# A change to a kernel

A Trainium2 kernel in raw Bass. Each change is traced through the code before it is run; then its result is given, and at the end why.

## The inputs

From the reference program:

~~~python
D_MODEL = 1024
BATCH = 1
SEQ = 512
DEPTH = 2
CHUNK = 64
PLE_DIM = 256
D_FF = 2816
RW_HEADS = 8
RW_HEAD_DIM = 64
RW_WIDTH = RW_HEADS * RW_HEAD_DIM
RW_CHUNK = CHUNK
RW_DECAY_LORA = 64
RW_AAA_LORA = 64
RW_GATE_LORA = 160
RW_GN_EPS = 64e-5
SB_HEADS = 4
SB_HEAD_DIM = 128
SB_WIDTH = SB_HEADS * SB_HEAD_DIM
SB_BLOCK = 128
HG_HEADS = 4
HG_EXPAND = 128
HG_HEAD_V = 128
HG_FWIDTH = HG_HEADS * HG_EXPAND
HG_VWIDTH = HG_HEADS * HG_HEAD_V
HG_CHUNK = 16
HG_EPS = 1e-5
N_BRANCH = 3
LN_EPS = 1e-5
ALPHA = (2 * DEPTH) ** 0.25
BETA = (8 * DEPTH) ** -0.25
RW_SPLITS = [RW_WIDTH, RW_WIDTH, RW_WIDTH, RW_DECAY_LORA, RW_AAA_LORA, RW_GATE_LORA]
RW_COLS = sum(RW_SPLITS)
SB_COLS = 3 * SB_WIDTH
HG_SPLITS = [HG_FWIDTH, HG_FWIDTH, HG_VWIDTH, HG_VWIDTH]
HG_COLS = sum(HG_SPLITS)
GATE_COLS = N_BRANCH * D_MODEL
IN_SPLITS = [RW_COLS, SB_COLS, HG_COLS, GATE_COLS]
IN_COLS = sum(IN_SPLITS)
kernel_name = "hybrid_rwkv7_stickbreak_hgrn2_macaron_deepnorm"
~~~

The reference program's inputs, by name, type and shape:

~~~text
x: float32 [1, 512, 1024]
p: float32 [2, 1, 512, 256]
ln_g: float32 [2, 4, 1024]
ln_b: float32 [2, 4, 1024]
ffn1_wg: float32 [2, 1024, 2816]
ffn1_wu: float32 [2, 1024, 2816]
ffn1_wd: float32 [2, 2816, 1024]
w_in: float32 [2, 1024, 8480]
rw_mu: float32 [2, 1824]
rw_w0: float32 [2, 512]
rw_w_up: float32 [2, 64, 512]
rw_a0: float32 [2, 512]
rw_a_up: float32 [2, 64, 512]
rw_g_up: float32 [2, 160, 512]
rw_k_k: float32 [2, 512]
rw_k_a: float32 [2, 512]
rw_r_k: float32 [2, 8, 64]
rw_gn_g: float32 [2, 512]
rw_gn_b: float32 [2, 512]
hg_lb_raw: float32 [2, 512]
hg_norm_g: float32 [2, 512]
w_br_rw: float32 [2, 512, 1024]
w_br_sb: float32 [2, 512, 1024]
w_br_hg: float32 [2, 512, 1024]
w_out: float32 [2, 1024, 1024]
ffn2_wg: float32 [2, 1024, 2816]
ffn2_wu: float32 [2, 1024, 2816]
ffn2_wd: float32 [2, 2816, 1024]
ple_gate: float32 [2, 1024, 1024]
ple_proj: float32 [2, 256, 1024]
~~~

## The kernel

This version passes the check below. Parts that the changes do not touch are left out, as marked.

~~~python
from contextlib import ExitStack
import numpy as np
import concourse.bass as bass
from concourse import mybir
F32 = mybir.dt.float32
F32R = mybir.dt.float32r
I32 = mybir.dt.int32
ALU = mybir.AluOpType
ACT = mybir.ActivationFunctionType
AX = mybir.AxisListType
P = 128
D = 1024
SEQ = 512
# ... lines 14 to 17 left out
NT = SEQ // P
# ... lines 19 to 23 left out
HALF = P // 2
HEAD = 64
NC = SEQ // HEAD
DECAY = float(np.exp(-0.5))
LOG_ZERO = -1e30
SS_SCALE = float(2.0 ** 20)
C_R, C_K, C_V, C_W, C_XG = 0, 512, 1024, 1536, 1664
C_SB = 1824
C_HG = C_SB + 1536
C_GATE = C_HG + 2048
K_ID, K_NTRI, K_NONE, K_ONES64, K_CAUSAL, K_RW, K_R64, K_HG = 0, 1, 2, 3, 4, 5, 6, 10
# ... lines 35 to 41 stand in the diff
FILL_LAST = {"pairs": 1, 2: 1, 3: 1, 4: 1, 5: 1, "last": 1, "solve": 1, "intra": 0, "chunk": (2, 5)}
FILL_PLACES = [FILL_MANY, FILL_MANY, FILL_FEW, FILL_LAST]
RAW_RING = 3
SPLIT_RING = 3
def constants():
    i = np.arange(P)[:, None]
    j = np.arange(P)[None, :]
    blocks = [i == j, -1.0 * (i >= j), -np.ones((P, P)), i // 64 == j // 64, i < j]
    pair = lambda late, early, h: (late // (2 * h) == early // (2 * h)) & (late // h % 2 == 1) & (early // h % 2 == 0)
    r, n = i % HEAD, np.arange(HEAD)[None, :]
# ... lines 52 to 58 stand in the diff
    def add(name, pieces, rows, widths):
        slots = []
        for s in range(rows // 256):
            slots.append([(w[s * 256:(s + 1) * 256, c:c + n].rearrange("(k p) n -> p k n", p=P), at, n)
                          for w, c, at, n in pieces])
        groups.append((name, slots, widths))
    four = [P] * 4
    for L in range(DEPTH):
        for f in range(2):
            wg, wu, wd = ((a["ffn1_wg"], a["ffn1_wu"], a["ffn1_wd"]), (a["ffn2_wg"], a["ffn2_wu"], a["ffn2_wd"]))[f]
            if f == 1:
                w_in = a["w_in"][L]
                def cols(name, c):
                    add(name, [(w_in, c, 0, 512)], D, four)
                for n in range(3):
                    cols(("sb", L, n), C_SB + 512 * n)
                for n in range(4):
                    cols(("hg", L, n), C_HG + 512 * n)
# ... lines 77 to 80 left out
                for half in range(2):
                    for br, (key, col) in enumerate((("w_br_sb", 1), ("w_br_hg", 2), ("w_br_rw", 0))):
                        cols(("gate", L, half, br), C_GATE + D * col + 512 * half)
# ... lines 84 to 94 left out
def build(nc, a, out, counts, banks_of):
    ctx = ExitStack()
    with ctx:
# ... lines 98 to 103 left out
        def step(name, *index, by=1):
            s = sem_of(name)
            reached[name] += by
            counts[(name, *index)] = reached[name]
            return s, by
        def after(name, *index):
            return sem_of(name), counts.get((name, *index), 1)
        def sb(stack, name, shape, dt=F32):
            return stack.enter_context(nc.sbuf_tensor(name, shape, dt))
        cons = sb(ctx, "cons", [P, N_CONST, P])
# ... lines 114 to 125 left out
        ps = [ctx.enter_context(nc.psum_tensor(f"ps{b}", [P, 512], F32)) for b in range(8)]
        def ident():
            return cons[:, K_ID, :]
# ... lines 129 to 142 left out
        with ExitStack() as own:
# ... lines 144 to 149 left out
            with ExitStack() as o1:
                hg_q = sb(o1, "hg_q", [P, 4, SEQ])
                hg_k = sb(o1, "hg_k", [P, 4, SEQ])
                hg_p = sb(o1, "hg_p", [P, 4, SEQ])
                hg_x = sb(o1, "hg_x", [P, 4, SEQ])
                hg_v = sb(o1, "hg_v", [P, NT, 512])
                hg_g = sb(o1, "hg_g", [P, NT, 512])
                hg_e = sb(o1, "hg_e", [P, 2, 1024])
                with ExitStack() as o2:
                    sb_q = sb(o2, "sb_q", [P, 4, SEQ])
                    sb_k = sb(o2, "sb_k", [P, 4, SEQ])
                    sb_v = sb(o2, "sb_v", [P, NT, 512])
                    sb_e = sb(o2, "sb_e", [P, 4, SEQ])
# ... lines 163 to 169 stand in the diff
                w_up = sb(o2, "w_up", [P, 512])
                g_up = sb(o2, "g_up", [P, 2, 512])
                gn_rows = sb(o2, "gn_rows", [P, 2, 512])
                rw_sw = sb(o2, "rw_sw", [P, SEQ])
                rw_a = sb(o2, "rw_a", [P, SEQ])
                rw_cs = sb(o2, "rw_cs", [P, SEQ])
                rw_e3 = sb(o2, "rw_e3", [P, SEQ])
                rw_e1 = sb(o2, "rw_e1", [P, SEQ])
# ... lines 178 to 217 left out
        def hg_decay(lev, which):
            buf = y_raw[:, 2, :, :].rearrange("p a n -> p (a n)") if lev % 2 else hg_e[:, :, :].rearrange("p a n -> p (a n)")
            return buf[:, 1024 * which:1024 * which + 1024]
        def hg_o_buf(t):
            return y_raw[:, 2, t, :]
        def hg_k_tok(t):
            return hg_K[:, t, :]
        def unit(hd):
# ... lines 226 to 231 stand in the diff
            return x.rearrange("p u (n two s) -> p u n two s", two=2, s=height)[:, :, :, which, :]
        def bank_units(b):
            return b[:, :].rearrange("p (u n) -> p u n", n=HEAD)
        def of_tiles(x, height, which):
            return x.rearrange("p t (n two s) -> p t n two s", two=2, s=height)[:, :, :, which, :]
        def bank_halves(b, height, which):
            return of_tiles(b[:, :].rearrange("p (t n) -> p t n", n=P), height, which)
        def core_banks_of(ft):
            return range(3, 8) if ft < 2 else range(4, 8)
        def rates_pe(pe, take, L, ft):
# ... lines 242 to 244 left out
            for name, rows, m in (("rww", slice(0, 64), "rw_sw"), ("rwa", slice(64, 128), "rw_a")):
                b = take((name, L, ft), (m, L, ft), core_banks_of(ft - 1))
                nc.tensor.matmul(b[:, :], w_up[rows, ft * P:(ft + 1) * P], lora_x[rows, 0, :], start=True,
                                 stop=True).then_inc(*step(f"{name}_done", L, ft))
        def key_norms_pe(pe, take, L, ft):
            pe.wait_ge(*after("rw_sq", L, ft))
            b = take(("rwss", L, ft), ("rw_ssmax", L, ft), core_banks_of(ft - 1))
            nc.tensor.matmul(b[:, :], cons[:, K_ONES64, :], rw_ss[:, :], start=True,
                             stop=True).then_inc(*step("rwss_done", L, ft))
        def output_gate_pe(pe, take, L, ft):
            b = take(("rwg", L, ft), ("rw_gated", L, ft), core_banks_of(ft + 1))
            for t in range(NT):
                nc.tensor.matmul(b[:, t * P:(t + 1) * P], lora_x[:, 1, t * P:(t + 1) * P], g_up[:, 0, ft * P:(ft + 1) * P],
                                 start=t == 0, stop=False, skip_group_check=True)
            for t in range(NT):
                ins = nc.tensor.matmul(b[:, t * P:(t + 1) * P], lora_x[0:32, 2, t * P:(t + 1) * P],
                                       g_up[0:32, 1, ft * P:(ft + 1) * P], start=False, stop=t == NT - 1, skip_group_check=True)
            ins.then_inc(*step("rwg_done", L, ft))
        def output_pe(pe, take, L, ft):
            pe.wait_ge(*after("rw_gated", L, ft))
            b = take(("rwo", L, ft), ("rw_yT", L, ft), core_banks_of(ft + 1))
            for t in range(NT):
                ins = nc.tensor.transpose(b[:, t * P:(t + 1) * P], yt[:, 0, t, :], ident())
            ins.then_inc(*step("rwo_done", L, ft))
        def rwkv_core_pe(pe, take_bank, used_last, advance, L, ft):
            fill = FILL_PLACES[ft]
            top = len(RX_LEVELS) - 1
            UNITS = [(hd, t) for t in range(NT) for hd in range(2)]
            def take(key, freed_by):
                return take_bank(key, freed_by, core_banks_of(ft))
            def unit_cols(hd, t):
                return slice(HEAD * (NT * hd + t), HEAD * (NT * hd + t) + HEAD)
            def token_major(i, src):
                b = take(("rwt", L, ft, i), ("rw_tok", L, ft, i))
                for t in range(NT):
                    ins = nc.tensor.transpose(b[:, t * P:(t + 1) * P], src(t), ident())
                ins.then_inc(*step("rwt_done", L, ft, i))
            def pairs(i, src):
                b = [take(("rwm", L, ft, i, hd), ("rw_mask", L, ft, i, hd)) for hd in range(2)]
                last = {}
                for t in range(NT):
                    for hd, cp in ((0, 0), (1, 1), (0, 1), (1, 0)):
                        c = t * P + HEAD * cp
                        last[hd] = nc.tensor.matmul(b[hd][unit(cp), t * P:(t + 1) * P].rearrange("p (a n) -> p a n", a=2),
                                                    src[unit(hd), c:c + HEAD], ar[unit(hd), t, :, unit(cp)], start=True, stop=True)
                for hd in range(2):
                    last[hd].then_inc(*step("rwm_done", L, ft, i, hd))
            def strips(lev):
                b = take(("rwx", L, ft, lev), ("rw_x", L, ft, lev) if lev else ("rw_inv", L, ft, 0))
# ... lines 294 to 298 left out
                for hd, t in UNITS:
                    for cp in range(2):
                        ins = nc.tensor.matmul(b[unit(cp), unit_cols(hd, t)], bm[unit(cp), hd, t, 0, :],
                                               ident()[unit(cp), unit(cp)] if lev == 0 else inv[unit(cp), NT * hd + t, :],
                                               start=True, stop=True)
                ins.then_inc(*step("rwx_done", L, ft, lev))
            def widen(lev):
                pe.wait_ge(*after("rw_x", L, ft, lev))
                pe.wait_ge(*after("rw_invT", L, ft, lev - 1))
                if lev < top:
                    b = take(("rwi", L, ft, lev), ("rw_inv", L, ft, lev))
                    for hd, t in UNITS:
                        for cp in range(2):
                            ins = nc.tensor.matmul(b[unit(cp), unit_cols(hd, t)], invT[unit(cp), NT * hd + t, :],
                                                   xl[unit(cp), NT * hd + t, :], start=True, stop=True)
                    ins.then_inc(*step("rwi_done", L, ft, lev))
                b = take(("rwj", L, ft, lev), ("rw_invT", L, ft, lev))
                for hd, t in UNITS:
                    for cp in range(2):
                        ins = nc.tensor.matmul(b[unit(cp), unit_cols(hd, t)], xl[unit(cp), NT * hd + t, :],
                                               invT[unit(cp), NT * hd + t, :], start=True, stop=True)
# ... lines 320 to 325 left out
            advance(fill["pairs"])
# ... lines 327 to 331 left out
            b = take(("rwb", L, ft), ("rw_bonus", L, ft))
# ... lines 333 to 338 left out
            def hgrn_output(h):
                for t in range(NT):
                    pe.wait_ge(*after("hg_ynorm", L, t))
                b = take(("hgt", L, h), ("hg_y", L, h))
                for t in range(NT):
                    ins = nc.tensor.transpose(b[:, t * P:(t + 1) * P], hg_o_buf(t)[:, h * P:(h + 1) * P], ident())
                ins.then_inc(*step("hgt_done", L, h))
            for lev in range(2, top + 1):
# ... lines 347 to 350 left out
                if lev == 2:
# ... lines 352 to 354 left out
                    b = take(("rwl", L, ft), ("rw_lakv", L, ft))
                    for hd, t in UNITS:
                        for cp in range(2):
                            ins = nc.tensor.matmul(b[unit(cp), unit_cols(hd, t)], km[unit(cp), hd, t, 0, :],
                                                   v_tok[unit(cp), ft % 2, t, unit(hd)], start=True, stop=True)
# ... lines 360 to 366 left out
                advance(fill[lev])
# ... lines 368 to 370 left out
            advance(fill["last"])
# ... lines 372 to 374 left out
            for hd in range(2):
                b = take(("rwu", L, ft, hd), ("rw_wu", L, ft, hd))
                for t in range(NT):
                    for cp in range(2):
                        ins = nc.tensor.matmul(b[unit(cp), t * P:(t + 1) * P], invT[unit(cp), NT * hd + t, :], rhs[unit(cp), hd, t, :],
                                               start=True, stop=True)
                ins.then_inc(*step("rwu_done", L, ft, hd))
            advance(fill["solve"])
            pe.wait_ge(*after("rw_tok", L, ft, 2))
            pe.wait_ge(*after("rw_tok", L, ft, 3))
            pq_bank = [take(("rwpq", L, ft, cp), ("rw_pq", L, ft, cp)) for cp in range(2)]
            d_bank = [take(("rwd", L, ft, cp), ("rw_d", L, ft, cp)) for cp in range(2)]
            for hd in range(2):
                pe.wait_ge(*after("rw_wu", L, ft, hd))
                for t in range(NT):
                    for cp in range(2):
                        nc.tensor.matmul(pq_bank[cp][unit(hd), t * HEAD:(t + 1) * HEAD], xx[unit(cp), hd, t, 0:HEAD],
                                         b_tok[unit(cp), t, unit(hd)], start=True, stop=True)
                for t in range(NT):
                    for cp in range(2):
                        ins = nc.tensor.matmul(pq_bank[cp][unit(hd), 256 + t * HEAD:256 + (t + 1) * HEAD], xx[unit(cp), hd, t, 0:HEAD],
                                               bm[unit(cp), hd, t, 1, :], start=True, stop=True)
                        if hd and t == NT - 1:
                            ins.then_inc(*step("rwpq_done", L, ft, cp))
                for t in range(NT):
                    for cp in range(2):
                        nc.tensor.matmul(d_bank[cp][unit(hd), t * HEAD:(t + 1) * HEAD], b_tok[unit(cp), t, unit(hd)],
                                         xx[unit(cp), hd, t, HEAD:P], start=t == 0, stop=False, skip_group_check=True)
                for t in range(NT):
                    for cp in range(2):
                        ins = nc.tensor.matmul(d_bank[cp][unit(hd), t * HEAD:(t + 1) * HEAD], k_tok[unit(cp), t, unit(hd)],
                                               v_tok[unit(cp), ft % 2, t, unit(hd)], start=False, stop=t == NT - 1,
                                               skip_group_check=True)
                        if hd and t == NT - 1:
                            ins.then_inc(*step("rwd_done", L, ft, cp))
            y_bank = [take(("rwy", L, ft, hd), ("rw_y2", L, ft, hd)) for hd in range(2)]
            for hd in range(2):
                for t in range(NT):
                    for cp in range(2):
                        nc.tensor.matmul(y_bank[hd][unit(cp), t * HEAD:(t + 1) * HEAD], bm[unit(cp), hd, t, 1, :],
                                         xx[unit(cp), hd, t, HEAD:P], start=t == 0, stop=False, skip_group_check=True)
                for t in range(NT):
                    for cp in range(2):
                        ins = nc.tensor.matmul(y_bank[hd][unit(cp), t * HEAD:(t + 1) * HEAD], km[unit(cp), hd, t, 1, :],
                                               v_tok[unit(cp), ft % 2, t, unit(hd)], start=False, stop=False, skip_group_check=True)
            ins.then_inc(*step("rwy_intra", L, ft))
            advance(fill["intra"])
# ... lines 422 to 424 left out
            for c in range(1, NC):
# ... lines 426 to 430 left out
                if c < NC - 1:
                    b = take_bank(("rws", L, ft, c), ("rw_state", L, ft, c), rest)
                    for hd in range(2):
                        ins = nc.tensor.matmul(b[unit(hd), 0:HEAD], pq[unit(hd), 0, c // 2, c % 2, :], state[unit(hd), :],
# ... lines 435 to 438 left out
                for hd in range(2):
                    ins = nc.tensor.matmul(y_bank[hd][unit(c % 2), (c // 2) * HEAD:(c // 2 + 1) * HEAD],
                                           pq[unit(hd), 1, c // 2, c % 2, :], state[unit(hd), :],
                                           start=False, stop=c == NC - 1, skip_group_check=True)
                    if c == NC - 1:
                        ins.then_inc(*step("rwy_done", L, ft, hd))
                if c in fill["chunk"]:
                    advance(1)
# ... lines 447 to 453 left out
        def prepare_dve(v, now, chain, L, ft):
# ... lines 455 to 495 left out
            v.tensor_scalar(rw_ss[:, :], ps[banks_of.get(("rwss", L, ft), 0)][:, :], 1e-24, None, ALU.max).then_inc(*step("rw_ssmax", L, ft))
# ... lines 497 to 534 left out
        def core_dve(v, now, chain, L, ft):
# ... lines 536 to 554 left out
            def keep_strips(lev):
                hgt = RX_LEVELS[lev]
                late = of_units(xl[:, :, :], hgt, 1)
                v.memset(late if lev == 1 else late[:, :, :, 0:hgt // 2], 0.0)
                now("rwx_done", L, ft, lev)
                mask = mask64(R64_PAIR + lev).rearrange("p (n two s) -> p n two s", two=2, s=hgt)[:, :, 0, :]
                v.tensor_tensor(of_units(xl[:, :, :], hgt, 0), of_units(bank_units(bank("rwx", L, ft, lev)), hgt, 0),
                                mask.unsqueeze(1).to_broadcast([P, 2 * NT, HEAD // (2 * hgt), hgt]), ALU.mult).then_inc(
# ... lines 563 to 570 left out
            v.tensor_tensor(invT[:, :, :], bm[:, :, :, 0, :].rearrange("p d t n -> p (d t) n"), all_units(mask64(R64_INVT)),
                            ALU.mult).then_inc(*step("rw_invT", L, ft, 0))
            now("rwx_done", L, ft, 0)
            v.tensor_tensor(inv[:, :, :], bank_units(bank("rwx", L, ft, 0)), all_units(mask64(R64_INV)), ALU.mult).then_inc(
# ... lines 575 to 583 left out
            for lev in range(1, top + 1):
                hgt = RX_LEVELS[lev]
# ... lines 586 to 588 left out
                if lev < top:
                    now("rwi_done", L, ft, lev)
                    now("rw_inv", L, ft, lev - 1)
                    early = of_units(inv[:, :, :], hgt, 0)
                    v.tensor_tensor(early, early, of_units(bank_units(bank("rwi", L, ft, lev)), hgt, 0), ALU.add).then_inc(
# ... lines 594 to 596 left out
                late = of_units(invT[:, :, :], hgt, 1)
                v.tensor_tensor(late, late, of_units(bank_units(bank("rwj", L, ft, lev)), hgt, 1), ALU.add).then_inc(
# ... lines 599 to 615 left out
            bh = [ps[banks_of.get(("rwy", L, ft, hd), 0)][:, 0:256].rearrange("p (t n) -> p t n", n=HEAD) for hd in range(2)]
# ... lines 617 to 623 left out
            for hd in range(2):
                v.tensor_tensor(yt[:, 0, :, unit(hd)], bh[hd], gn_st[:, 0, :, hd:hd + 1].to_broadcast([P, NT, HEAD]),
# ... lines 626 to 633 left out
        def gated_dve(v, now, chain, L, ft):
            wide = lambda x: x.rearrange("p t d -> p (t d)").unsqueeze(2).to_broadcast([P, 2 * NT, HEAD])
            row = lambda i: gn_rows[:, i, ft * P:(ft + 1) * P].unsqueeze(1).to_broadcast([P, NT, P])
# ... lines 637 to 649 left out
            v.tensor_tensor(yt[:, 0, :, :], yt[:, 0, :, :], ps[banks_of.get(("rwg", L, ft), 0)][:, :].rearrange("p (t n) -> p t n", n=P),
# ... lines 651 to 653 left out
        def _(pe):
            order = list(range(8))
            every, dense_banks, core_banks = range(8), range(4), range(4, 8)
# ... lines 657 to 659 left out
            def take(key, freed_by, among=every):
                b = next(x for x in order if x in among)
                order.remove(b)
                order.append(b)
                if b in holder:
                    pe.wait_ge(*after(*holder[b]))
                holder[b] = freed_by
                banks_of[key] = b
                return ps[b]
# ... lines 669 to 671 left out
            def dense(name, x, feature_major, freed, own_x=None, among=every, tail=0):
# ... lines 673 to 678 left out
                def products(i, kk, m):
                    r, k, ins = (n0 + i) % SPLIT_RING, 2 * i + kk, None
                    if k == 0:
                        out_b.append(take((*name, m), freed(m), among))
                    for xp, wp in ((0, 0), (1, 0), (0, 1)):
# ... lines 684 to 697 left out
                        elif wp == 1 and kk == 1 and m == n_tiles - 1:
# ... lines 699 to 725 left out
            def advance(g, blocks):
                for _ in range(blocks):
                    next(g, None)
            def to_feature_major(L, q):
# ... lines 730 to 734 left out
                for ks, ts in parts:
                    if q < 0:
                        pe.wait_ge(*after(f"x_in{ks[0] // 4}"))
                    for t in ts:
                        if q >= 0 and ks[0] == 0:
                            pe.wait_ge(*after("xn_ready", L, q, t))
                        for k in ks:
                            if t == 0:
                                b[k] = take(("hT", L, q, k), ("hT_raw", L, q, k))
                            ins = nc.tensor.transpose(b[k][:, t * P:(t + 1) * P], h_tok[:, t, k * P:(k + 1) * P], ident())
# ... lines 745 to 748 left out
            def ffn(L, f, q):
# ... lines 750 to 753 left out
                if f == 0:
                    pe.wait_ge(*after("par_in", L))
                    b = take(("par", L), ("par_done", L))
                    nc.tensor.transpose(b[:, 0:P], par[:, :], ident()).then_inc(*step("par_T", L))
                else:
                    pe.wait_ge(*after("p_in", L))
                    for k in range(2):
                        b = take(("pT", L, k), ("pT_rest", L, k))
                        for t in range(NT):
                            ins = nc.tensor.transpose(b[:, t * P:(t + 1) * P], p_tok[:, t, k * P:(k + 1) * P], ident())
# ... lines 764 to 771 left out
            for L in range(DEPTH):
# ... lines 773 to 783 left out
                fill = hg_projections()
# ... lines 785 to 787 left out
                for h in range(4):
                    zb = {}
                    for kb in range(3, -1, -1):
                        zb[kb] = take(("sbz", L, h, kb), ("sb_exp", L, h, kb), core_banks)
                        nc.tensor.matmul(zb[kb][:, kb * P:SEQ], sb_k[:, h, kb * P:(kb + 1) * P], sb_q[:, h, kb * P:SEQ],
                                         start=True, stop=False, skip_group_check=True).then_inc(*step("sbz_done", L, h, kb))
                    advance(fill, 16)
                    for kb in range(3, -1, -1):
                        pe.wait_ge(*after("sb_sp", L, h, kb))
                        for k2 in range(kb, 4):
                            ins = nc.tensor.matmul(zb[kb][:, k2 * P:SEQ], cons[:, K_NTRI if k2 == kb else K_NONE, :],
                                                   sb_sp[:, k2, k2 * P:SEQ], start=False, stop=k2 == 3, skip_group_check=True)
                        ins.then_inc(*step("sb_logit", L, h, kb))
                    advance(fill, 8)
                    o = take(("sby", L, h), ("sb_y", L, h), core_banks)
                    for kb in range(4):
                        pe.wait_ge(*after("sb_att", L, h, kb))
                        ins = nc.tensor.matmul(o[:, kb * P:SEQ], sb_v[:, kb, h * P:(h + 1) * P], sb_att[:, kb, kb * P:SEQ],
                                               start=kb == 0, stop=kb == 3, skip_group_check=True)
                    ins.then_inc(*step("sby_done", L, h))
                    advance(fill, 8)
                run(fill)
                def rwkv_projections():
                    yield from dense(("lora", L), hT, True, lambda m: ("lora_in", L, m), among=dense_banks)
                    yield from dense(("rkv", L, 0), hT, True, lambda m: ("rkv_in", L, 0, m), among=dense_banks)
                fill = rwkv_projections()
                pe.wait_ge(*after("hg_kx", L))
# ... lines 815 to 829 stand in the diff
                        yield from dense(("rkv", L, ft), hT, True, lambda m: ("rkv_in", L, ft, m), among=range(3))
                    yield from dense(("gate", L, 0, 0), hT, True, lambda m: ("gate_sig", L, 0, 0, m), among=dense_banks)
                fill = later_projections()
                pe.wait_ge(*after("hg_K", L, 99))
                for t in range(NT):
                    b = take(("hgk", L, t), ("hg_ktok", L, t), core_banks)
                    for h in range(4):
                        ins = nc.tensor.transpose(b[:, h * P:(h + 1) * P], hg_x[:, h, t * P:(t + 1) * P], ident())
                    ins.then_inc(*step("hgk_done", L, t))
                advance(fill, 3)
                rates_pe(pe, take, L, 0)
                for t in range(NT - 1):
                    pe.wait_ge(*after("hg_ktok", L, t))
                    b = take(("hgd", L, t), ("hg_state", L, t, 3), core_banks)
                    for h in range(4):
                        ins = nc.tensor.matmul(b[:, h * P:(h + 1) * P], hg_k_tok(t)[:, h * P:(h + 1) * P],
                                               hg_v[:, t, h * P:(h + 1) * P], start=True, stop=True)
                    ins.then_inc(*step("hgd_done", L, t))
                    if t < 2:
# ... lines 849 to 863 stand in the diff
                advance(fill, 6)
                for ft in range(4):
                    rwkv_core_pe(pe, take, used_last, lambda n: advance(fill, n), L, ft)
                output_gate_pe(pe, take, L, 3)
                run(fill)
                for half in range(2):
                    for br in range(3):
                        if half or br:
# ... lines 872 to 874 left out
                        if half == br == 0:
                            output_pe(pe, take, L, 3)
# ... lines 877 to 893 left out
        def _(pool):
            nc.gpsimd.memset(zero[:, :], 0.0).then_inc(*step("zero_set"))
            pool.wait_ge(*after("zero_set"))
            for n, (pieces, g, i) in enumerate(slot_list):
# ... lines 898 to 902 left out
                for kk in range(2):
                    nc.gpsimd.tensor_tensor(w_split[0][:, q, kk, 0:w], w_raw[:, r, kk, 0:w], zero[:, 0:1].to_broadcast([P, w]),
# ... lines 905 to 910 left out
        def _(sp):
            x_t = a["x"][0].rearrange("(t p) d -> p t d", p=P)
            flat = cons[:, :, :].rearrange("p a n -> p (a n)")
            sp.dma_start(flat[:, 0:P], a["consts"][:, 0:P]).then_inc(*step("ident_in", by=16))
            for half in range(2):
                cols = slice(512 * half, 512 * half + 512)
                sp.dma_start(h_tok[:, :, cols], x_t[:, :, cols]).then_inc(*step(f"x_in{half}", by=16))
# ... lines 918 to 942 left out
        def _(act):
            def chain(ins):
                ins.then_inc(*step("act_chain"))
                act.wait_ge(*after("act_chain"))
            def now(name, *index):
                act.wait_ge(*after(name, *index))
# ... lines 949 to 962 left out
            def param_columns(L):
# ... lines 964 to 966 left out
                nc.scalar.activation(parT[:, :], ps[banks_of.get(("par", L), 0)][:, 0:P], ACT.Copy).then_inc(*step("par_done", L))
                now("par_done", L)
            def feature_major(L, q, scale):
                for k in range(KD):
                    b = ps[banks_of.get(("hT", L, q, k), 0)]
# ... lines 972 to 991 left out
            def ffn(L, f):
                for g in range(FT // 2):
                    for m in range(2):
# ... lines 995 to 997 left out
                        b = ps[banks_of.get(("up", L, f, g, m), 0)]
# ... lines 999 to 1003 left out
                else:
                    for k in range(2):
                        now("pT_done", L, k)
                        nc.scalar.activation(pT[0][:, k, :], ps[banks_of.get(("pT", L, k), 0)][:, :], ACT.Copy).then_inc(
                            *step("pT_high", L, k))
            def hgrn_inputs(L, n):
                def bank(m):
                    now("dense_done", "hg", L, n, m)
                    return ps[banks_of.get(("hg", L, n, m), 0)]
                if n == 0:
                    for m in range(4):
                        nc.scalar.activation(hg_q[:, m, :], bank(m)[:, :], ACT.Sigmoid).then_inc(*step("hg_in", L, 0, m))
                if n == 1:
                    for m in range(4):
                        nc.scalar.activation(hg_k[:, m, :], bank(m)[:, :], ACT.Copy).then_inc(*step("hg_in", L, 1, m))
                if n == 2:
                    for m in range(4):
                        nc.scalar.activation(hg_v[:, m, :], bank(m)[:, :], ACT.Copy).then_inc(*step("hg_in", L, 2, m))
# ... lines 1022 to 1024 left out
            def forget_abs(L, second):
                e = hg_e[:, :, :].rearrange("p a n -> p (a n)")
                src = hg_k
# ... lines 1028 to 1034 left out
                if second:
                    nc.scalar.activation(hg_k[:, :, :], hg_k[:, :, :], ACT.Exp).then_inc(*step("hg_kx", L))
# ... lines 1037 to 1039 left out
            def lora_inputs(L):
                for m in range(3):
# ... lines 1042 to 1045 left out
                    nc.scalar.activation(rw_u[0:w, m, 1:SEQ + 1], ps[banks_of.get(("lora", L, m), 0)][0:w, :], ACT.Copy).then_inc(
                        *step("lora_in", L, m))
            def rkv_inputs(L, ft):
                for m in range(3):
# ... lines 1050 to 1054 left out
                    nc.scalar.activation(rw_u[:, m, 1:SEQ + 1], ps[banks_of.get(("rkv", L, ft, m), 0)][:, :], ACT.Copy).then_inc(
                        *step("rkv_in", L, ft, m))
            def rates(L, ft):
# ... lines 1058 to 1060 left out
                nc.scalar.activation(rw_sw[:, :], ps[banks_of.get(("rww", L, ft), 0)][:, :], ACT.Sigmoid,
                                     bias=parT[:, R_W0 + ft:R_W0 + ft + 1]).then_inc(*step("rw_sw", L, ft))
                now("rwa_done", L, ft)
                nc.scalar.activation(rw_a[:, :], ps[banks_of.get(("rwa", L, ft), 0)][:, :], ACT.Sigmoid,
# ... lines 1065 to 1076 left out
            def hgrn_norm(L):
                now("hg_rinv", L)
                for t in range(NT):
                    now("hg_o", L, t)
# ... lines 1081 to 1084 left out
            def hgrn_output(L, h):
                now("hgt_done", L, h)
                nc.scalar.activation(y_raw[:, 1, h, :], ps[banks_of.get(("hgt", L, h), 0)][:, :], ACT.Copy,
# ... lines 1088 to 1092 left out
            def token_major(L, ft, i):
                now("rwt_done", L, ft, i)
                b = ps[banks_of.get(("rwt", L, ft, i), 0)]
# ... lines 1096 to 1111 left out
            def output(L, ft):
                now("rwo_done", L, ft)
                nc.scalar.activation(y_raw[:, 2, ft, :], ps[banks_of.get(("rwo", L, ft), 0)][:, :], ACT.Copy).then_inc(
# ... lines 1115 to 1118 left out
            for L in range(DEPTH):
# ... lines 1120 to 1129 left out
                for n in range(3):
                    dst = (sb_q, sb_k, sb_v)[n]
                    for m in range(4):
                        now("dense_done", "sb", L, n, m)
                        b = ps[banks_of.get(("sb", L, n, m), 0)]
                        nc.scalar.activation(dst[:, m, :], b[:, :], ACT.Copy, scale=P ** -0.5 if n == 0 else 1.0).then_inc(
                            *step("sb_in", L, n, m))
                for h in range(4):
# ... lines 1138 to 1156 left out
                    for kb in range(3, -1, -1):
                        b = ps[banks_of.get(("sbz", L, h, kb), 0)]
                        cols = slice(kb * P, SEQ)
# ... lines 1160 to 1162 left out
                        nc.scalar.activation(sb_att[:, kb, cols], b[:, cols], ACT.Exp).then_inc(*step("sb_exp", L, h, kb))
                    now("sby_done", L, h)
                    nc.scalar.activation(y_raw[:, 0, h, :], ps[banks_of.get(("sby", L, h), 0)][:, :], ACT.Copy).then_inc(
# ... lines 1166 to 1170 left out
                nc.scalar.activation(hg_Q[:, :, :], hg_q[:, :, :], ACT.Copy).then_inc(*step("hg_Q0", L))
                for lev in range(len(HG_LEVELS)):
                    hgt, n = HG_LEVELS[lev], 2048 // (2 * HG_LEVELS[lev])
# ... lines 1174 to 1178 left out
                    if lev >= 2:
                        now("hg_K", L, lev - 2)
                    view = lambda t_: t_[:, :, :].rearrange("p h (n two s) -> p (h n) two s", two=2, s=hgt)
                    e0, e1 = [hg_decay(lev, i).rearrange("p (n s) -> p n s", s=hgt) for i in range(2)]
# ... lines 1183 to 1193 left out
                now("hg_pupd", L, len(HG_LEVELS) - 1)
                nc.scalar.activation(hg_x[:, :, :], hg_x[:, :, :], ACT.Exp).then_inc(*step("hg_expX", L))
                nc.scalar.activation(hg_p[:, :, :], hg_p[:, :, :], ACT.Exp).then_inc(*step("hg_expP", L))
                for t in range(NT):
                    now("hgk_done", L, t)
                    nc.scalar.activation(hg_k_tok(t), ps[banks_of.get(("hgk", L, t), 0)][:, :], ACT.Copy).then_inc(
# ... lines 1200 to 1202 left out
                for t in range(NT):
                    now("hgo_done", L, t)
                    for h in range(4):
                        ins = nc.scalar.activation(y_raw[:, 1, t, h * P:(h + 1) * P], ps[banks_of.get(("hgo", L, t), 0)][:, h * P:(h + 1) * P],
# ... lines 1207 to 1214 left out
                for ft in range(4):
# ... lines 1216 to 1224 left out
                    nc.scalar.activation(rhs[:, :, :, HEAD:P].rearrange("p d t n -> p (d t) n"),
                                         ps[banks_of.get(("rwl", L, ft), 0)][:, :].rearrange("p (u n) -> p u n", n=HEAD),
# ... lines 1227 to 1242 left out
                    for hd in range(2):
                        now("rwu_done", L, ft, hd)
                        nc.scalar.activation(xx[:, hd, :, :].rearrange("p t n -> p (t n)"),
                                             ps[banks_of.get(("rwu", L, ft, hd), 0)][:, :], ACT.Copy).then_inc(*step("rw_wu", L, ft, hd))
                    for cp in range(2):
                        now("rwd_done", L, ft, cp)
                        nc.scalar.activation(d_mat.rearrange("p (t two) n -> p t two n", two=2)[:, :, cp, :],
                                             ps[banks_of.get(("rwd", L, ft, cp), 0)][:, 0:256].rearrange("p (t n) -> p t n", n=HEAD),
# ... lines 1251 to 1258 left out
                for half in range(2):
                    for br in range(3):
                        for m in range(4):
# ... lines 1262 to 1264 left out
                            nc.scalar.activation(gate_s[:, m, :], ps[banks_of.get(("gate", L, half, br, m), 0)][:, :],
# ... lines 1266 to 1274 left out
                for half in range(2):
                    for m in range(4):
# ... lines 1277 to 1279 left out
                        nc.scalar.activation(ple_sig[:, m, :], ps[banks_of.get(("pgate", L, half, m), 0)][:, :], ACT.Sigmoid).then_inc(
# ... lines 1281 to 1288 left out
        def _(dve):
            def chain(ins):
                ins.then_inc(*step("dve_chain"))
                dve.wait_ge(*after("dve_chain"))
            def now(name, *index):
                dve.wait_ge(*after(name, *index))
# ... lines 1295 to 1330 left out
            def ffn(L, f):
                for g in range(FT // 2):
                    for m in range(2):
                        now("silu_done", L, f, g, m)
                        now("dense_done", "up", L, f, g, m + 2)
                        b = ps[banks_of.get(("up", L, f, g, m + 2), 0)]
# ... lines 1337 to 1342 left out
                if f == 1:
                    for k in range(2):
                        now("pT_high", L, k)
                        v.tensor_tensor(pT[1][:, k, :], ps[banks_of.get(("pT", L, k), 0)][:, :], pT[0][:, k, :].bitcast(F32),
                                        ALU.subtract).then_inc(*step("pT_rest", L, k))
                residual("down", L, 2 * f, (f,))
            def residual(name, L, q, extra):
                for half in range(2):
                    for m in range(4):
                        now("dense_done", name, L, *extra, half, m)
                        b = ps[banks_of.get((name, L, *extra, half, m), 0)]
# ... lines 1354 to 1368 left out
            def forget_gate(L):
                e = hg_e[:, :, :].rearrange("p a (b n) -> p (a b) n", n=SEQ)
                now("hg_ln1", L)
                chain(v.scalar_tensor_tensor(hg_p[:, :, :], hg_k[:, :, :], 0.0, e, ALU.min, ALU.subtract))
                for m in range(4):
                    chain(v.tensor_scalar(hg_p[:, m, :], hg_p[:, m, :], lbT[:, 4 + m:5 + m], None, ALU.add))
                    v.tensor_scalar(hg_x[:, m, :], hg_p[:, m, :], lbT[:, m:m + 1], None, ALU.subtract)
                    v.tensor_tensor(hg_k[:, m, :], hg_p[:, m, :], hg_k[:, m, :], ALU.subtract).then_inc(*step("hg_bf", L, m))
# ... lines 1377 to 1389 left out
            for L in range(DEPTH):
# ... lines 1391 to 1405 left out
                for h in range(4):
                    for kb in range(3, -1, -1):
                        b = ps[banks_of.get(("sbz", L, h, kb), 0)]
                        cols = slice(kb * P, SEQ)
                        diag = slice(kb * P, kb * P + P)
# ... lines 1411 to 1413 left out
                        v.scalar_tensor_tensor(sb_sp[:, kb, cols], b[:, cols], 0.0, sb_e[:, kb, cols], ALU.max, ALU.add).then_inc(
                            *step("sb_sp0", L, h, kb))
                        now("sb_sp0", L, h, kb)
                        v.tensor_tensor(sb_sp[:, kb, diag], sb_sp[:, kb, diag], cons[:, K_CAUSAL, :], ALU.mult).then_inc(
# ... lines 1418 to 1420 left out
                    for kb in range(3, -1, -1):
                        diag = slice(kb * P, kb * P + P)
                        now("sb_exp", L, h, kb)
                        v.scalar_tensor_tensor(sb_att[:, kb, diag], sb_att[:, kb, diag], 3e38, cons[:, K_CAUSAL, :], ALU.min,
                                               ALU.mult).then_inc(*step("sb_att", L, h, kb))
                    if h == 2:
                        forget_gate(L)
                now("sb_y", L, 3)
                now("hg_Q0", L)
                now("hg_lf", L, 3)
# ... lines 1431 to 1452 stand in the diff
                    view = lambda t_: t_[:, :, :].rearrange("p h (n two s) -> p (h n) two s", two=2, s=hgt)
                    e0, e1 = [hg_decay(lev, i).rearrange("p (n s) -> p n s", s=hgt) for i in range(2)]
                    now("hg_ep", L, lev)
                    if lev:
                        now("hg_ex", L, lev)
                    chain(v.tensor_tensor(view(hg_x)[:, :, 0, :], view(hg_x)[:, :, 0, :],
                                          view(hg_p)[:, :, 1, hgt - 1:hgt].to_broadcast([P, n, hgt]), ALU.add))
                    v.tensor_tensor(view(hg_p)[:, :, 1, :], view(hg_p)[:, :, 1, :],
# ... lines 1461 to 1467 stand in the diff
                    if lev == 4:
                        lora_mix(L)
                now("hg_expX", L)
# ... lines 1471 to 1477 stand in the diff
                v.tensor_copy(bm[:, :, :, 0, :].rearrange("p d t n -> p (d t) n"), all_units(mask64(R64_EYE)))
                v.memset(bm[:, :, :, 1, :], 0.0)
                v.memset(km[:, :, :, :, :], 0.0)
                chain(v.memset(rk_sel[:, :, :], 0.0))
                for hd in range(2):
                    ins = v.tensor_copy(rk_sel[unit(hd), :, hd], parT[unit(hd), R_RK:R_RK + 4])
                ins.then_inc(*step("rk_sel", L))
                now("hgk_done", L, NT - 1)
# ... lines 1486 to 1489 left out
                for t in range(NT - 1):
# ... lines 1491 to 1493 left out
                    b = ps[banks_of.get(("hgd", L, t), 0)]
                    for h in range(4):
                        if t == 0:
                            v.tensor_copy(hg_S[:, 1, h, :], b[:, h * P:(h + 1) * P]).then_inc(*step("hg_state", L, t, h))
                        else:
                            v.scalar_tensor_tensor(hg_S[:, t + 1, h, :], hg_S[:, t, h, :], lbT[:, 8 + 4 * h + t:9 + 4 * h + t],
# ... lines 1500 to 1504 left out
                for t in range(NT):
                    now("hg_osq", L, t)
                    now("hg_in", L, 3, t)
                    v.tensor_tensor(hg_o_buf(t), ps[banks_of.get(("hgo", L, t), 0)][:, :], hg_g[:, t, :], ALU.mult).then_inc(
                        *step("hg_o", L, t))
# ... lines 1510 to 1528 left out
                for half in range(2):
                    for br in range(3):
# ... lines 1531 to 1535 left out
                        for m in range(4):
                            now("gate_sig", L, half, br, m)
                            now("dense_done", "branch", L, half, br, m)
                            b = ps[banks_of.get(("branch", L, half, br, m), 0)]
# ... lines 1540 to 1555 left out
                for half in range(2):
                    for m in range(4):
                        now("ple_sig", L, half, m)
                        now("dense_done", "pproj", L, half, m)
                        b = ps[banks_of.get(("pproj", L, half, m), 0)]
# ... lines 1561 to 1573 left out
    counts, banks_of = {}, {}
# ... lines 1575 to 1588 left out
~~~

## The check

Each version is built for the chip and then run in the instruction-level simulator with its race detector on. The run must end, and the outputs must be finite and agree with the reference within bounds. A version can fail by a data race, a semaphore race, a deadlock, NaN or inf, wrong values, a read of memory that it has not written, or a refusal by the build. The simulator fills memory that was never written with NaN and refuses most reads of bytes that still belong to an earlier tile.

## Change 1, to the kernel above

~~~diff
--- before.py
+++ after.py
@@ -35,7 +35,7 @@
 R64_INV, R64_INVT, R64_PAIR, R64_EYE = 0, 1, 1, 7
 RX_LEVELS = [1, 2, 4, 8, 16, 32]
 HG_LEVELS = [1, 2, 4, 8, 16, 32, 64]
-N_CONST = K_HG + len(HG_LEVELS)
+N_CONST = K_HG + (len(HG_LEVELS) - 1) // 2
 R_LNG, R_LNB, R_MU, R_W0, R_A0, R_KK, R_KA, R_RK, R_LB, R_HN = 0, 32, 64, 79, 83, 87, 91, 95, 99, 107
 FILL_MANY = {"pairs": 1, 2: 2, 3: 2, 4: 3, 5: 3, "last": 2, "solve": 2, "intra": 2, "chunk": (1, 2, 3, 4, 5, 6, 7)}
 FILL_FEW = {"pairs": 1, 2: 1, 3: 2, 4: 2, 5: 2, "last": 1, "solve": 1, "intra": 1, "chunk": (1, 3, 5, 6, 7)}
@@ -52,7 +52,7 @@
     blocks += [r < n, r <= n]
     blocks += [pair(r, n, 1) | (r == n), pair(n, r, 1) | (r == n)]
     blocks += [pair(r, n, h) for h in RX_LEVELS[1:]] + [r == n]
-    blocks += [pair(j, i, h) for h in HG_LEVELS]
+    blocks += [pair(n, r, h) for h in HG_LEVELS[:-1]]
     return np.concatenate([np.asarray(b, np.float32) for b in blocks], axis=1)
 def dense_groups(a):
     groups = []
@@ -163,7 +163,7 @@
                 with ExitStack() as o2:
                     hg_Q = sb(o2, "hg_Q", [P, 4, SEQ])
                     hg_K = sb(o2, "hg_K", [P, 4, SEQ])
-                    hg_att = sb(o2, "hg_att", [P, NT, 4, P])
+                    hg_att = sb(o2, "hg_att", [P, 2, NT, 4, HALF])
                     hg_S = sb(o2, "hg_S", [P, NT, 4, P])
             with ExitStack() as o2:
                 rkv = sb(o2, "rkv", [P, 3, SEQ])
@@ -226,6 +226,8 @@
             return slice(HEAD * hd, HEAD * hd + HEAD)
         def mask64(i):
             return cons[:, K_R64:K_R64 + 4, :].rearrange("p a n -> p (a n)")[:, HEAD * i:HEAD * i + HEAD]
+        def pair_mask(lev):
+            return cons[:, K_HG:K_HG + 3, :].rearrange("p a n -> p (a n)")[:, HALF * lev:HALF * lev + HALF]
         def all_units(m_):
             return m_.unsqueeze(1).to_broadcast([P, 2 * NT, HEAD])
         def of_units(x, height, which):
@@ -815,15 +817,24 @@
                 for lev in range(-1, len(HG_LEVELS)):
                     if lev >= 0:
                         pe.wait_ge(*after("hg_K", L, lev))
-                    for t in range(NT):
-                        b = take(("hga", L, lev, t), ("hg_att", L, lev, t), core_banks)
-                        for h in range(4):
-                            tok = slice(t * P, (t + 1) * P)
-                            kk_, qq_ = (hg_k, hg_q) if lev < 0 else (hg_K, hg_Q)
-                            ins = nc.tensor.matmul(b[:, h * P:(h + 1) * P], kk_[:, h, tok], qq_[:, h, tok], start=True, stop=True)
-                        ins.then_inc(*step("hga_done", L, lev, t))
+                    kk_, qq_ = (hg_k, hg_q) if lev < 0 else (hg_K, hg_Q)
+                    for two in range(2):
+                        b = take(("hga", L, lev, two), ("hg_att", L, lev, two), core_banks)
+                        for t in (2 * two, 2 * two + 1):
+                            for h in range(4):
+                                c = 256 * (t % 2) + HALF * h
+                                for cp in range(2):
+                                    early = slice(t * P + HALF * cp, t * P + HALF * cp + HALF)
+                                    if lev < len(HG_LEVELS) - 1:
+                                        ins = nc.tensor.matmul(b[unit(cp), c:c + HALF], kk_[:, h, early], qq_[:, h, early],
+                                                               start=True, stop=True)
+                                    elif cp == 0:
+                                        late = slice(t * P + HALF, t * P + P)
+                                        ins = nc.tensor.matmul(b[unit(0), c:c + HALF], kk_[:, h, early], qq_[:, h, late],
+                                                               start=True, stop=True)
+                        ins.then_inc(*step("hga_done", L, lev, two))
                     if lev < 6:
-                        advance(fill, 6)
+                        advance(fill, 7)
                 run(fill)
                 def later_projections():
                     for ft in range(1, 4):
@@ -849,15 +860,19 @@
                         advance(fill, 3)
                 for t in range(NT):
                     b = take(("hgo", L, t), ("hg_o", L, t), core_banks)
-                    pe.wait_ge(*after("hg_att", L, len(HG_LEVELS) - 1, t))
+                    pe.wait_ge(*after("hg_att", L, len(HG_LEVELS) - 1, t // 2))
                     if t:
                         pe.wait_ge(*after("hg_state", L, t - 1, 3))
                     for h in range(4):
-                        ins = nc.tensor.matmul(b[:, h * P:(h + 1) * P], hg_att[:, t, h, :], hg_v[:, t, h * P:(h + 1) * P],
-                                               start=True, stop=t == 0)
+                        cols = slice(h * P, (h + 1) * P)
+                        for late, early in ((0, 0), (1, 1), (1, 0)):
+                            ins = nc.tensor.matmul(b[unit(late), cols], hg_att[unit(early), late - early, t, h, :],
+                                                   hg_v[unit(early), t, cols], start=h == 0 and late == early,
+                                                   stop=t == 0 and h == 3, skip_group_check=True)
+                    for h in range(4):
                         if t:
                             ins = nc.tensor.matmul(b[:, h * P:(h + 1) * P], hg_Q[:, h, t * P:(t + 1) * P],
-                                                   hg_S[:, t, h, :], start=False, stop=True)
+                                                   hg_S[:, t, h, :], start=False, stop=h == 3, skip_group_check=True)
                     ins.then_inc(*step("hgo_done", L, t))
                 advance(fill, 9)
                 key_norms_pe(pe, take, L, 0)
@@ -1431,22 +1446,27 @@
                 now("hg_kx", L)
                 v.memset(rw_u[:, :, 0:1], 0.0).then_inc(*step("rw_u0", L))
                 v.tensor_copy(hg_K[:, :, :], hg_k[:, :, :])
-                chain(v.memset(hg_att[:, :, :, :], 0.0))
+                chain(v.memset(hg_att[:, 0, :, :, :], 0.0))
                 def keep_pairs(lev):
-                    for t in range(NT):
-                        now("hga_done", L, lev, t)
+                    for two in range(2):
+                        now("hga_done", L, lev, two)
                         if lev >= 0:
-                            now("hg_att", L, lev - 1, t)
-                        b = ps[banks_of.get(("hga", L, lev, t), 0)]
+                            now("hg_att", L, lev - 1, two)
+                        b = ps[banks_of.get(("hga", L, lev, two), 0)]
+                        if lev == len(HG_LEVELS) - 1:
+                            v.tensor_copy(hg_att[0:HALF, 1, 2 * two:2 * two + 2, :, :].rearrange("p t h n -> p (t h n)"),
+                                          b[0:HALF, :]).then_inc(*step("hg_att", L, lev, two))
+                            continue
+                        kept = hg_att[:, 0, 2 * two:2 * two + 2, :, :].rearrange("p t h n -> p (t h) n")
                         if lev < 0:
-                            v.copy_predicated(hg_att[:, t, :, :], ident().bitcast(I32).unsqueeze(1).to_broadcast([P, 4, P]),
-                                              b[:, :].rearrange("p (h n) -> p h n", h=4)).then_inc(*step("hg_att", L, lev, t))
+                            v.copy_predicated(kept, mask64(R64_EYE).bitcast(I32).unsqueeze(1).to_broadcast([P, 8, HALF]),
+                                              b[:, :].rearrange("p (u n) -> p u n", n=HALF)).then_inc(*step("hg_att", L, lev, two))
                         else:
                             hgt = HG_LEVELS[lev]
-                            mask = of_tiles(cons[:, K_HG + lev:K_HG + lev + 1, :].bitcast(I32), hgt, 1).to_broadcast(
-                                [P, 4, HALF // hgt, hgt])
-                            v.copy_predicated(of_tiles(hg_att[:, t, :, :], hgt, 1), mask, bank_halves(b, hgt, 1)).then_inc(
-                                *step("hg_att", L, lev, t))
+                            mask = pair_mask(lev).rearrange("p (n two s) -> p n two s", two=2, s=hgt)[:, :, 1, :]
+                            v.copy_predicated(of_units(kept, hgt, 1), mask.bitcast(I32).unsqueeze(1).to_broadcast(
+                                [P, 8, HALF // (2 * hgt), hgt]), of_units(bank_units(b), hgt, 1)).then_inc(
+                                *step("hg_att", L, lev, two))
                 for lev in range(len(HG_LEVELS)):
                     hgt = HG_LEVELS[lev]
                     n = 2048 // (2 * hgt)
@@ -1461,7 +1481,7 @@
                                     view(hg_p)[:, :, 0, hgt - 1:hgt].to_broadcast([P, n, hgt]), ALU.add).then_inc(*step("hg_pupd", L, lev))
                     now("hg_pupd", L, lev)
                     if lev:
-                        now("hga_done", L, lev - 1, NT - 1)
+                        now("hga_done", L, lev - 1, 1)
                         v.tensor_tensor(view(hg_K)[:, :, 0, :], view(hg_k)[:, :, 0, :], e1, ALU.mult)
                     v.tensor_tensor(view(hg_Q)[:, :, 1, :], view(hg_q)[:, :, 1, :], e0, ALU.mult).then_inc(*step("hg_K", L, lev))
                     keep_pairs(lev - 1)
@@ -1471,7 +1491,7 @@
                 v.tensor_tensor(hg_x[:, :, :], hg_k[:, :, :], hg_x[:, :, :], ALU.mult).then_inc(*step("hg_K", L, 99))
                 keep_pairs(len(HG_LEVELS) - 1)
                 now("hg_expP", L)
-                now("hga_done", L, len(HG_LEVELS) - 1, NT - 1)
+                now("hga_done", L, len(HG_LEVELS) - 1, 1)
                 v.tensor_copy(lbT[:, 8:24].rearrange("p (h t) -> p h t", h=4),
                               hg_p[:, :, :].rearrange("p h (t n) -> p h t n", n=P)[:, :, :, P - 1])
                 v.tensor_tensor(hg_Q[:, :, :], hg_q[:, :, :], hg_p[:, :, :], ALU.mult).then_inc(*step("hg_glast", L))
~~~

### Trace

1. The hunks, in diff order.
   - Constants: `N_CONST` becomes 10 + 6//2 = 13. The seven 128-wide pair masks become six 64-wide ones.
   - `hg_att` becomes `[P, 2, NT, 4, HALF]`.
   - `pair_mask` is new.
   - PE scores: two `hga` banks per level instead of four, 64-wide products, and `advance(fill, 7)`.
   - PE output: `hgo` is now three 64-row products per head, then the `hg_S` products.
   - DVE: the memset covers plane 0 only, and `keep_pairs` runs over `two`.
   - DVE waits: two `hga_done` waits now name index 1.

2. Do the constants line up? `K_HG` is 10. The blocks before it are five 128-wide, then two 64-wide (`K_RW`), then INV and INVT, five pair masks and EYE, which is eight 64-wide or four slots. That is 5 + 1 + 4 = 10. Six masks of 64 columns fill slots 10 to 12, so the total is 13. `pair_mask(5)` reads columns 320 to 384 of 384. `pair(n, r, h)` has the column as late and the row as early, as `pair(j, i, h)` had. `mask64(7)` is EYE. This closes.

3. Space: the old `hg_att` held 4·4·128 = 2048 floats, and the new one holds 2·4·4·64 = 2048. `cons` shrinks.

4. Are the score products right and legal? Take lev = -1, two = 0, t = 0, h = 0. At c = 0, cp 0 writes partitions 0–63 from tokens 0–63, and cp 1 writes 64–127 from tokens 64–127. The last trip of two = 1 is t = 3, h = 3, where c = 256 + 192 = 448, ending at column 512. K is all 128 feature rows in each product, so the only difference between neighbours is the column tile. The Trainium skill (PSUM) allows different column tiles into one bank at once. Each product is complete by itself, so cleared bits lose nothing. At lev 6 only partitions 0–63 are written, with keys 0–63 against queries 64–127. The DVE reads `b[0:HALF, :]` there, which is exactly those rows.

5. Do the views in `keep_pairs` agree? `kept` is [P, 8, 64] with u = 4(t%2) + h. `bank_units(b)` has the same u, from c = 256(t%2) + 64h. At hgt = 1 the mask is [P, 32, 1] broadcast to [P, 8, 32, 1]. At hgt = 32 it is [P, 8, 1, 32]. The mask is 4-byte, seen as I32. The destination is SBUF and the bank is the only PSUM tensor input. Shapes close.

6. Is plane 1 of `hg_att` read unwritten? Its memset is gone. The only read is `hg_attn` index `late - early` = 1. Correction: the buffer is `hg_att`, and that index occurs only for (1, 0), on `unit(0)`. The lev 6 `tensor_copy` writes rows 0–63 for t = 2·two and 2·two + 1. PE waits for `("hg_att", L, len(HG_LEVELS) - 1, t // 2)` before reading. Closed by that wait.

7. Semaphores: at each level `hga_done` rises by 2 and `hg_att` by 2, on both sides. `now("hga_done", L, lev - 1, 1)` names the last increment before `hg_K` and `hg_Q` are overwritten. The final wait (6, 1) precedes the last `hg_Q` write. No old index is left in a printed wait.

8. Could `advance(fill, 7)` block PE on a bank whose release depends on PE? The fill has three lora and three rkv tiles over four banks, so its fifth take needs `lora_in` 0. The sticks-part budget of 32 advances per four-tile group suggests 24 steps for three tiles. That puts the take after lev 2's scores rather than lev 3's. By then `hga_done` of lev 2 is issued, so DVE can reach `hg_pupd` 4 and ACT can pass its `hg_K` 2 and 3 waits. DVE's `lora_mix(L)` stands at lev 4, so ACT must supply lora near there. The ACT call is in left-out lines. The printed waits show no cycle.

9. `hgo` values: at h = 0, `start` is true for (0, 0) and (1, 1). These clear quadrants 0–1 and then 2–3 of the bank. (1, 0) has start false and adds onto columns 0–127. Heads 1 to 3 find bits clear, so their (0, 0) and (1, 1) overwrite and (1, 0) adds. Then `hg_Q` × `hg_S` adds for t > 0. `hg_att` gives [early, late], contracted with `hg_v[unit(early)]` into `unit(late)`. The arithmetic matches the reference if the writes land in turn.

10. Do they land in turn? The new loop is `for late, early in ((0, 0), (1, 1), (1, 0))`. Its row tile is `unit(early)` and its column tile `unit(late)`. For t = 0, h = 0:
    - (0, 0): rows 0–63 into partitions 0–63.
    - (1, 1): rows 64–127 into partitions 64–127.
    - (1, 0): rows 0–63 into partitions 64–127.

    The second and third come from different row tiles of one tiling mode. They write the same bank and the same two quadrants, even the same 128 columns. The next head's (1, 1) again follows (1, 0) into those quadrants. The pattern repeats up to h = 3 and for every t.

11. Does program order cover this? The Trainium skill (PSUM) states that different row tiles may not access one bank at the same time and that software must synchronise them. Two such TensorE writes into one bank × quadrant raise the collision error at four or more fp32 columns, and here there are 128. The tensor engine page says row tiles run concurrently, with starts about 4 ns apart, so in-order issue and completion do not separate the streams. The loop has no `then_inc` until the last `ins`, and no `pe.wait_ge` between products.

12. How do the untouched parts treat the same hazard? `pairs` picks the bank by `hd`, its row tile. `pq_bank[cp]` and `d_bank[cp]` pick the bank by the row tile `cp`. `strips` has row and column tile equal, so each quadrant sees one row tile. Only `y_bank` changes row tile within a quadrant: intra uses `unit(cp)`, and the chunk loop uses `unit(hd)`. Between the two stands `step("rwy_intra", L, ft)`. Its waiter is in left-out lines, but its position fits an ordering of exactly this kind. The new `hgo` block has nothing like it.

13. The `hg_S` products that follow use K = 128 and all output rows, so they share rows with both half-height tiles. They do not order the earlier pair.

14. Weighing: masks, shapes, bits, semaphore counts and first writes all close. The remaining place is the `hgo` bank, where (1, 1) and (1, 0) write one bank × quadrant from two row tiles with nothing between. It occurs at t = 0 in the first layer, on every schedule. The forecast is a data race, in the form of a PSUM bank conflict between two TensorE writes. The doubt left is whether the detector treats PE program order as enough.

Verdict before the run: it fails with a data race (chance of passing: 24 in 100).

### Result

The version failed with a data race.

~~~text
PsumBankConflict: PSUM bank conflict (core 0): PE WRITE(ps4) and the earlier PE WRITE(ps4) both use PSUM bank 4, partitions 64-95, and nothing orders them: the earlier instruction is PE instruction #2836 and engine PE is only synchronized with PE instructions through #2804. PSUM collision: two Tensor Engine matmuls from different row tiles (stationary operands at SBUF partitions 64 and 0, tiling mode 64x64) write the same PSUM bank quadrant (partitions 64-127 and 64-127) without ordering. The PE array runs different row tiles of one tiling mode concurrently; on trn2 this is NRT error 1004 (PSUM_COLLISION) at 4 or more fp32 columns per matmul and silently wrong sums at 1-2 columns.
Prior Instruction I-3342 :  PE Matmult out=[dt.float32@ps4_set+32768:[[512, 64], [1, 128]]] in=[dt.float32@hg_v_set+131072:[[2048, 64], [1, 128]], dt.float32@hg_att_set+131072:[[2048, 64], [1, 64]]] start_tensor_calc=True stop_tensor_calc=False tile_size=(64, 64) tile_position=(64, 64) 
Current Instruction I-3343 :  PE Matmult out=[dt.float32@ps4_set+32768:[[512, 64], [1, 128]]] in=[dt.float32@hg_v_set:[[2048, 64], [1, 128]], dt.float32@hg_att_set+1024:[[2048, 64], [1, 64]]] start_tensor_calc=False stop_tensor_calc=False tile_size=(64, 64) tile_position=(0, 64) 
~~~

## Trying a fix

Steps 10 and 11 found it: I-3342 is (1, 1), rows from 64, and I-3343 is (1, 0), rows from 0, both at t = 0, h = 0 in `ps4`, partitions 64-127. A repair must make the late half one 128-row product, so plane 1 also needs the late rows' scores.

~~~diff
--- before.py
+++ after.py
@@ -866,7 +866,7 @@
                     for h in range(4):
                         cols = slice(h * P, (h + 1) * P)
-                        for late, early in ((0, 0), (1, 1), (1, 0)):
-                            ins = nc.tensor.matmul(b[unit(late), cols], hg_att[unit(early), late - early, t, h, :],
-                                                   hg_v[unit(early), t, cols], start=h == 0 and late == early,
+                        for late, rows in ((0, unit(0)), (1, slice(0, P))):
+                            ins = nc.tensor.matmul(b[unit(late), cols], hg_att[rows, late, t, h, :],
+                                                   hg_v[rows, t, cols], start=h == 0,
                                                    stop=t == 0 and h == 3, skip_group_check=True)
                     for h in range(4):
@@ -1455,4 +1455,6 @@
                         b = ps[banks_of.get(("hga", L, lev, two), 0)]
                         if lev == len(HG_LEVELS) - 1:
+                            v.tensor_copy(hg_att[HALF:P, 1, 2 * two:2 * two + 2, :, :].rearrange("p t h n -> p (t h n)"),
+                                          hg_att[HALF:P, 0, 2 * two:2 * two + 2, :, :].rearrange("p t h n -> p (t h n)"))
                             v.tensor_copy(hg_att[0:HALF, 1, 2 * two:2 * two + 2, :, :].rearrange("p t h n -> p (t h n)"),
                                           b[0:HALF, :]).then_inc(*step("hg_att", L, lev, two))
~~~

Partitions 64-127 of each `hgo` bank now receive only 128-row products, and partitions 0-63 only row tile 0 among half-height ones. The added copy follows the wait for `hg_att` of level 5 and precedes the increment that PE awaits. Space and counts stay. The risk is the full `hg_S` product after a 64x64 one, but `output_gate_pe` already mixes tiling modes in one bank. Later code may still hide a fault; a pass is likely. Chance of passing: 86 in 100.

The patched version passed the check.

The run confirms that the conflict is gone and no hidden fault followed; the patched version was not run on a chip. The patch cures the fault without a new wait: in partitions 64-127 each product spans all 128 rows. It gives up the two 64-row products of the late half and adds two DVE copies per layer. The two hunks were run only together. The sentence before the patch that a repair must make the late half one 128-row product is too strict: separate banks for the two row tiles, with their sums added afterwards, or a completion wait between their products would also keep the writes apart.

## Why change 1 failed

The rule is in the Trainium skill (PSUM): different row tiles of one tiling mode may not write one bank × quadrant at the same time, and software must order them. Queue order does not.

A chip would be harmed: the skill page reports error 1004 as measured at four or more columns. The old kernel used 128-row operands there, hence a single row tile.

The trace in hindsight. Steps 10 and 11 decided it, with the true cause and the exact first pair.

Step 8's place for the take, after lev 2's scores rather than lev 3's, fits its own figure of 24 steps for three tiles. `products` takes a tile's bank at `k == 0`, with `k = 2 * i + kk`, so in the group's first slot; if the slots are the outer loop, the fifth take comes soon after step 24. Advances of 7 reach 28 after lev 2, where advances of 6 reached 24 there and 30 after lev 3. The loop order and the step count are in left-out lines, so this stays an estimate.

The patched version keeps `advance(fill, 7)`, the masks and the shape of `hg_att`, so in the simulator the doubts about a deadlock and shapes are settled. Plane 1 now holds the late rows' scores too, and the run found no unwritten read. Step 14's doubt about PE program order is settled by the message. Step 12's remark on the waiter of `rwy_intra` rested on left-out lines. No second fault was named.

To carry over. When a full-height matmul is split by rows into pieces that write one PSUM bank, list row tile and output quadrants for each piece. Two row tiles of one tiling mode on one bank × quadrant need a completion wait or an explicit drain between them, even on PE alone and even at disjoint columns, unless they are moved apart, for instance to separate banks or quadrants, or joined into one full-height product.
